# A change to a kernel

A Trainium2 kernel in raw Bass. Each change is traced through the code before it is run; then its result is given, and at the end why.

## The inputs

From the reference program:

~~~python
D_MODEL = 1024
BATCH = 1
SEQ = 512
DEPTH = 1
CHUNK = 64
CONV_CH = 512
CONV_WIDTH = 31
HG_HEADS = 4
HG_DK = 128
HG_DV = 128
HG_WIDTH = HG_HEADS * HG_DK
SB_HEADS = 8
SB_DH = 64
SB_WIDTH = SB_HEADS * SB_DH
N_BRANCH = 3
D_FF = 4 * D_MODEL
QBLK = 128
EPS = 1e-6
IN_SIZES = (CONV_CH, CONV_CH, HG_WIDTH, HG_WIDTH, HG_HEADS * HG_DV, HG_HEADS * HG_DV,
            SB_WIDTH, SB_WIDTH, SB_WIDTH, N_BRANCH * D_MODEL)
D_IN = int(sum(IN_SIZES))
SPLIT_IDX = [int(v) for v in np.cumsum(IN_SIZES)[:-1]]
_first_inputs = first_inputs
_narrow_inputs = first_inputs
DEPTH_2 = 2
N_HEADS = 8
HEAD_DIM = 128
D_ATTN = N_HEADS * HEAD_DIM
Q_BLOCK = 128
FORGET_BIAS = 2.0
D_RNN = D_MODEL
N_RNN_BLOCKS = 16
RNN_BLOCK = D_RNN // N_RNN_BLOCKS
CONV_WIDTH_2 = 4
LRU_C = 8.0
D_FF_2 = 2816
NORM_EPS = 1e-6
N_IN = 3 * D_ATTN + N_HEADS + 2 * D_RNN + 2 * D_MODEL
_drawn_inputs = setup_inputs
def setup_inputs(seed=0):
    out = dict(first_inputs(seed))
    for name, value in second_inputs(seed + 1).items():
        if name != "x":
            out[name + "_2"] = value
    return out
def setup_inputs(seed=0):
    import zlib
    import numpy as np
    out = dict(_drawn_inputs(seed))
    spreads = {}
    factors = {'gate_b': 4.997,
     'conv_ln_b': 3.172,
     'sb_qn_g': 4.384,
     'sb_kn_g': 3.059,
     'ffn1_norm_2': 4.953,
     'mix_norm_2': 4.656,
     'q_norm_2': 8.0,
     'k_norm_2': 8.0,
     'conv_b_2': 2.959,
     'lru_b_a_2': 8.0,
     'lru_b_x_2': 8.0,
     'ffn2_norm_2': 5.709}
    for name, (base, spread) in spreads.items():
        noise = np.random.default_rng([zlib.crc32(name.encode()), seed]).standard_normal(out[name].shape)
        drawn = base * np.exp(spread * noise) if base else spread * noise
        out[name] = __import__('jax').numpy.asarray(drawn.astype(out[name].dtype))
    for name, factor in factors.items():
        out[name] = (out[name] * factor).astype(out[name].dtype)
    return out
~~~

## The kernel

This version passes the check below. Parts that the changes do not touch are left out, as marked.

~~~python
from contextlib import ExitStack, contextmanager
import concourse.bass as bass
from concourse import mybir
F32 = mybir.dt.float32
F32R = mybir.dt.float32r
I8 = mybir.dt.int8
ALU = mybir.AluOpType
ACT = mybir.ActivationFunctionType
AX_X = mybir.AxisListType.X
P = 128
S = 512
D = 1024
KT = D // P
TT = S // P
RING = 3
QUAD = P // 4
WIDE = 4
MODS = 6 * KT
MOD_RING = 8
# ... lines 20 to 27 left out
SB_DH = 64
MLP_CHUNKS = 4 * D // (2 * P)
LAYERS = 2
# ... lines 31 to 46 stand in the diff
    PAR1[_name] = (sum(n for _, n in PAR1.values()), _n)
N_PAR1 = sum(n for _, n in PAR1.values())
PAR2 = {}
# ... lines 50 to 52 left out
    PAR2[_name] = (sum(n for _, n in PAR2.values()), _n)
N_PAR2 = sum(n for _, n in PAR2.values())
class Count:
    def __init__(self):
        self.n = 0
        self.turns = []
        self.ring = 2
        self.shift = 0
    def at(self, more=0):
        value = self.n + more
        for register, per in self.turns:
            value = register * per + value
        return value
    def widen(self):
        self.ring, self.shift = WIDE, (2 - self.n) % WIDE
    def quarter(self, more):
        value = 16 * ((self.n + more) // RING + 1)
        for register, per in self.turns:
            value = register * (16 * per // RING) + value
        return value
class Counts:
    def __init__(self):
        self.a = Count()
        self.act = Count()
        self.arg = Count()
        self.aux = Count()
        self.conv = Count()
        self.cum = Count()
        self.decay = Count()
# ... lines 82 to 87 stand in the diff
        self.hid = Count()
        self.level = Count()
# ... lines 90 to 93 left out
        self.par = Count()
# ... lines 95 to 99 left out
        self.rt = Count()
        self.sc = Count()
        self.scaled = Count()
        self.scan = Count()
        self.spl = Count()
        self.sums = Count()
# ... lines 106 to 110 left out
        self.tiles = Count()
        self.turn = Count()
# ... lines 113 to 119 stand in the diff
                      self.rounded, "rt": self.rt, "sc": self.sc, "scaled": self.scaled, "scan": self.scan, "spl": self.spl, "singles": self.singles, "sq": self.sq, "split": self.split, "sums": self.sums, "squares": self.squares, "t": self.t, "tiles": self.tiles, "turn":
                      self.turn, "units": self.units, "wf": self.wf, "z": self.z}
@contextmanager
def loop(eng, trips, counts, **per):
    before = {k: v.n for k, v in counts.named.items()}
    with eng.Fori(0, trips) as i:
        for name, n in per.items():
            counts.named[name].turns.append((i, n))
        yield i
        went = {k: v.n - before.get(k, 0) for k, v in counts.named.items() if v.n != before.get(k, 0)}
        assert went == {k: n for k, n in per.items() if n}, went
        for name in per:
            counts.named[name].turns.pop()
    for name, n in per.items():
        counts.named[name].n += (trips - 1) * n
def need(eng, sem, value):
    if not isinstance(value, int) or value > 0:
        eng.wait_ge(sem, value)
def build(nc, x_t, c_row, par1, par2, lru, forget, mod_w, first, stream, cum_rows, out_t):
    with ExitStack() as ctx:
        def sb(name, shape, dt=F32):
            return ctx.enter_context(nc.sbuf_tensor(name, shape, dt))
        def sem(name):
            return ctx.enter_context(nc.semaphore(name))
        ps = ctx.enter_context(nc.psum_tensor("ps", [P, 8, S], F32))
        raw = sb("raw", [P, RING, D])
        w_hi = sb("w_hi", [P, RING, D], F32R)
        w_lo = sb("w_lo", [P, RING, D], F32R)
        a_hi, a_lo = sb("a_hi", [P, KT, S], F32R), sb("a_lo", [P, KT, S], F32R)
        b_hi, b_lo = sb("b_hi", [P, KT, S], F32R), sb("b_lo", [P, KT, S], F32R)
        xres = sb("xres", [P, KT, S])
        params = sb("params", [P, max(N_PAR1, N_PAR2)])
# ... lines 152 to 157 left out
        before = sb("before", [P, P])
# ... lines 159 to 161 left out
        sgate = sb("sgate", [P, 2, S])
        row_tile = sb("row_tile", [P, S])
# ... lines 164 to 169 stand in the diff
            for d in dims:
                n *= d
            assert at + n <= ARENA
            flat = arena[:, at:at + n]
            if len(dims) == 1:
                return flat
            names = "abc"[:len(dims)]
            return flat.rearrange(f"p ({' '.join(names)}) -> p {' '.join(names)}", **dict(zip(names, dims)))
        def par(table, name, i=0, n=1):
            at, size = table[name]
            assert i + n <= size
            return params[:, at + i:at + i + n]
# ... lines 182 to 194 left out
        N0 = ARENA - BRANCH - 4 * S
        rt, tt, sq_sum = area(N0, S), area(N0 + S, 2, S), area(N0 + 3 * S, S)
# ... lines 197 to 216 left out
        SB_W = [S - P * j for j in range(TT)]
# ... lines 218 to 236 left out
        HALF = P // 2
        lru_w, xc_turned = area(0, 2, KT, HALF), area(2 * KT * HALF, 2, S)
        assert 2 * KT * HALF + 2 * S <= R0
        XW = TAPS_2 - 1 + S + 1
        xr = area(R0, 2, XW)
# ... lines 242 to 257 left out
        probs = area(T0, 2, S)
# ... lines 259 to 264 stand in the diff
        x_part_loaded = [sem(f"x_part_loaded{i}") for i in range(4)]
        first_loaded = [sem(f"first_loaded{k}") for k in range(KT)]
        masks_ready, c_spread = sem("masks_ready"), sem("c_spread")
        even_squares, pair_squares, first_summed, first_rt, x_scaled, first_ready = (
            sem("even_squares"), sem("pair_squares"), sem("first_summed"), sem("first_rt"), sem("x_scaled"), sem("first_ready"))
        mod_loaded = [sem(f"mod_loaded{i}") for i in range(MOD_RING)]
        late_loaded = [sem(f"late_loaded{i}") for i in range(2)]
        raw_loaded = [sem(f"raw_loaded{i}") for i in range(RING)]
        mod_used, mod_ready, c_ready, consts_ready = sem("mod_used"), sem("mod_ready"), sem("c_ready"), sem("consts_ready")
        hi_ready, lo_ready = sem("hi_ready"), sem("lo_ready")
        tiles_done, act_evacuated, dve_evacuated, aux_evacuated = (
            sem("tiles_done"), sem("act_evacuated"), sem("dve_evacuated"), sem("aux_evacuated"))
# ... lines 277 to 279 left out
        stat_done, rt_ready, normalised = sem("stat_done"), sem("rt_ready"), sem("normalised")
        t_ready, op_rounded, op_ready, hidden_ready = sem("t_ready"), sem("op_rounded"), sem("op_ready"), sem("hidden_ready")
# ... lines 282 to 286 left out
        z_done, z_read, log1p_ready, sp_ready, arg_done, diag_ready, a_ready, sigmoid_ready = (
            sem("z_done"), sem("z_read"), sem("log1p_ready"), sem("sp_ready"), sem("arg_done"), sem("diag_ready"), sem("a_ready"),
            sem("sigmoid_ready"))
        spl_logged, spl_ready = (
            sem("spl_logged"), sem("spl_ready"))
        f_asked, f_logged, cum_ready, cum_stored, cum_spread = (
            sem("f_asked"), sem("f_logged"), sem("cum_ready"), sem("cum_stored"), sem("cum_spread"))
# ... lines 294 to 301 stand in the diff
            def load_x(i):
                sp.dma_start(xres[:, 2 * i:2 * i + 2, :], x_t[:, 2 * i:2 * i + 2, :]).then_inc(x_part_loaded[i], 16)
            sp.dma_start(c_line, c_row).then_inc(c_loaded, 16)
            load_x(0)
            load_x(1)
            sp.dma_start(params[:, 0:N_PAR1], par1).then_inc(par_loaded, 16)
            load_x(2)
            load_x(3)
            def load_mod(n):
                if n >= MOD_RING:
                    sp.wait_ge(mod_used, n + 1 - MOD_RING)
                sp.dma_start(mod_stage[:, n % MOD_RING, :], mod_w[n // 2 if n % 2 else KT + n // 2]).then_inc(mod_loaded[n % MOD_RING], 16)
            def load_raw(s):
                sp.dma_start(raw[:, s, :], stream[s]).then_inc(raw_loaded[s], 16)
            for n in range(MOD_FIRST):
                load_mod(n)
                if n % 2:
# ... lines 319 to 329 stand in the diff
            for s in range(RING):
                sp.wait_ge(raw_loaded[s], 16 * (TURNS + 1))
            sp.wait_ge(out_stored, 16 * KT)
        @block.gpsimd
        def _(pool):
# ... lines 335 to 384 left out
            for m, second in halves:
                pool.affine_select(out=second, in_=second, compare_op=ALU.is_ge, fill=0.0, base=m - 1,
# ... lines 387 to 399 stand in the diff
            def mm3(out, hi, lo, x_hi, x_lo, start, stop):
                pe.matmul(out, lo, x_hi, start=start, stop=False)
                pe.matmul(out, hi, x_lo, start=False, stop=False)
                return pe.matmul(out, hi, x_hi, start=False, stop=stop)
            def unit():
                pe.wait_ge(lo_ready, c.units.at(1))
# ... lines 406 to 418 left out
            OF_A, OF_B = (a_hi, a_lo), (b_hi, b_lo)
            def project(bank, between=None, of=OF_A):
                s = unit()
                x_hi, x_lo = of
# ... lines 423 to 439 left out
            def project_merged():
                x_hi, x_lo = OF_A
                slots, banks, last = [], [], [None, None]
# ... lines 443 to 455 left out
            def project_half(first, after=None, fresh=False):
                s = unit()
                for m in range(2):
                    bank = bank_v()
# ... lines 460 to 464 left out
                                   k == 0, k == 3)
# ... lines 466 to 477 stand in the diff
                            last = mm3(ps[:, bank, :], w_hi[:, s, w], w_lo[:, s, w], a_hi[:, 2 * part + k, :], a_lo[:, 2 * part + k, :],
                                       k == 0, k == 1)
                        tile(last)
# ... lines 481 to 738 left out
            def ffn():
                def up():
                    for bank in (bank_a, bank_a, bank_v, bank_v):
                        project(bank(), of=OF_B)
                c.dve.ring = WIDE
# ... lines 744 to 756 stand in the diff
                need(pe, lru_scanned, c.scan.at(-1))
                pe.wait_ge(rt_ready, c.rt.at(0))
                if pair % 2:
                    pe.wait_ge(dve_evacuated, c.dve.at(0))
# ... lines 761 to 764 left out
                low, high, i_gate = slice(0, HALF), slice(HALF, P), i_gates[pair % 2]
                def quarter(t, rows, turned):
                    cols = rows if not turned else low if rows == high else high
                    out, x = (r_gate, xc_turned) if turned else (i_gate, xc_pairs[:, pair % 2, :, :])
                    return pe.matmul(out[cols, t, :], lru_w[rows, 0 if turned else 1, 2 * pair + t, :], x[rows, t, :], start=True, stop=True)
# ... lines 770 to 775 left out
            def forget_quarters():
                bank = bank_v()
# ... lines 778 to 875 left out
        def _(act):
# ... lines 877 to 882 left out
            def round_unit(slot, loaded):
                act.wait_ge(raw_loaded[slot], loaded)
                act.activation(w_hi[:, slot, :], raw[:, slot, :], ACT.Copy).then_inc(hi_ready, 1)
            def tick(ahead=0):
                need(act, tiles_done, c.tiles.at(ahead))
                round_unit((c.units.n + LEAD) % RING, c.units.quarter(LEAD))
                c.units.n += 1
# ... lines 890 to 904 left out
            def pass_v(n=1):
                c.tiles.n += n
                c.dve.n += n
# ... lines 908 to 1188 left out
            def project_v(n):
                for m in range(n):
                    tick()
                    pass_v()
# ... lines 1193 to 1242 left out
            def load_layer(layer):
                act.wait_ge(op_ready, c.op.at(0))
                act.dma_start(params[:, 0:N_PAR2], par2[layer]).then_inc(par_loaded, 16)
                act.dma_start(arena[:, 0:2 * KT * HALF], lru[layer]).then_inc(lru_loaded, 16)
                act.dma_start(forget_w[:, :, :], forget[layer]).then_inc(forget_loaded, 16)
# ... lines 1248 to 1253 left out
            def down():
                for u in range(2):
                    tick()
                    pass_v(4)
# ... lines 1258 to 1265 left out
            with loop(act, MLP_CHUNKS // 3, c, units=12, tiles=30, act=6, dve=24, hid=6):
                for chunk in range(3):
                    mlp_up()
                    down()
# ... lines 1270 to 1287 stand in the diff
                act.activation(tmp8, tmp8, ACT.Exp, scale=-1.0)
# ... lines 1289 to 1398 left out
            for layer in range(LAYERS):
# ... lines 1400 to 1497 left out
                raw_after_project("ffn2_g")
                gate_tiles(False)
                pass_v()
                project_v(1)
                if layer + 1 < LAYERS:
                    load_layer(layer + 1)
                ffn_chunks()
                if layer + 1 < LAYERS:
                    act.wait_ge(par_loaded, 32 + 16 * (layer + 1))
                    raw_after_down("ffn1_g")
                else:
                    down()
        @block.vector
        def _(dve):
# ... lines 1512 to 1778 left out
            for j in range(CT):
                last = dve.tensor_tensor(conv_out[:, j, :], conv_out[:, j, :], rt, ALU.mult)
# ... lines 1781 to 1862 left out
            def add_tiles(scales, squares=False):
                for m, scale in scales:
                    if squares and m == KT - 1:
                        add_square(m - 1)
                    add_tile(m, scale)
                    if squares and 0 < m < KT - 1:
                        add_square(m - 1)
# ... lines 1870 to 1887 left out
            def hidden(part, m, t):
                n = 2 * part + m
                dve.drain()
                dve.tensor_copy(a_hi[:, n, :], t)
                dve.drain()
                dve.tensor_tensor(a_lo[:, n, :], t, a_hi[:, n, :].bitcast(F32), ALU.subtract).then_inc(hidden_ready, 1)
# ... lines 1894 to 1901 left out
            ffn_out = [(m, 0.5) for m in range(KT)]
            c.dve.ring = WIDE
            mlp_up(0)
            with loop(dve, MLP_CHUNKS // 3, c, tiles=30, act=6, dve=24):
                for chunk in range(3):
                    mlp_up((chunk + 1) % 3)
                    dve.drain()
                    add_tiles(mlp_out)
# ... lines 1910 to 1918 stand in the diff
                    dve.tensor_tensor(y, y, rt, ALU.mult)
                    dve.drain()
                    dve.wait_ge(act_evacuated, c.act.at(m - 1))
# ... lines 1922 to 1935 stand in the diff
                dve.wait_ge(act_evacuated, c.act.at(0))
# ... lines 1937 to 2022 left out
            def queries_keys_values(g, beside):
                for n in range(4):
# ... lines 2025 to 2029 left out
                    if n:
                        done = n - 1
# ... lines 2032 to 2035 left out
                beside(9)
# ... lines 2037 to 2043 stand in the diff
                dve.wait_ge(spl_logged, c.spl.at(1))
# ... lines 2045 to 2074 left out
            def beside_norm(k):
                if k == 0:
                    conv4(0)
                if k in (1, 2):
                    y = v_tile()
                    dve.tensor_tensor(gr[:, 0, k - 1, :], y, rt, ALU.mult).then_inc(dve_evacuated, 1)
# ... lines 2081 to 2083 left out
            for layer in range(LAYERS):
                c.dve.ring = WIDE
# ... lines 2086 to 2092 stand in the diff
                scale_tile()
                scale_tile()
# ... lines 2095 to 2135 left out
                dve.wait_ge(act_evacuated, c.act.at(0))
                gated_split(merged2, attn_gate)
                dve.drain()
                c.dve.widen()
                add_raw([(m, 1.0) for m in range(KT)], "ffn2_g", True)
# ... lines 2141 to 2147 stand in the diff
                else:
                    add_tiles(ffn_out)
            assert c.dve.at(0) == V_TILES, c.dve.n
def kernel(**inputs):
# ... lines 2152 to 2157 left out
    def units(w):
# ... lines 2159 to 2177 left out
    gate = units(cut(4608, 3 * D))
    order = weave((units(cut(0, 512)), 1), (units(cut(512, 512)), 1))
# ... lines 2180 to 2192 left out
    for l in range(LAYERS):
# ... lines 2194 to 2197 left out
        at = 3 * D + HEADS
# ... lines 2199 to 2219 left out
        par2.append(np.concatenate([
            tall(a["ffn1_norm_2"][l]), tall(a["mix_norm_2"][l]), tall(a["ffn2_norm_2"][l]), tall(b[0:D]), tall(b[D:2 * D]),
            tall(b[2 * D:3 * D]), b_f, tall(b[at:at + D]), tall(b[at + D:at + 2 * D]), tall(b[at + 2 * D:at + 3 * D]),
# ... lines 2223 to 2230 stand in the diff
        tall(a["conv_ln_b"]), tall(a["hgrn_lb"]), tall(a["hgrn_norm_g"]), tall(twice(a["sb_qn_g"])), tall(twice(a["sb_kn_g"])),
# ... lines 2232 to 2250 left out
~~~

## The check

Each version is built for the chip and then run in the instruction-level simulator with its race detector on. The run must end, and the outputs must be finite and agree with the reference within bounds. A version can fail by a data race, a semaphore race, a deadlock, NaN or inf, wrong values, a read of memory that it has not written, or a refusal by the build. The simulator fills memory that was never written with NaN and refuses most reads of bytes that still belong to an earlier tile.

## Change 1, to the kernel above

~~~diff
--- before.py
+++ after.py
@@ -31,16 +31,25 @@
 HEADS = 8
 TAPS_2 = 4
 FFN_CHUNKS = 2816 // (2 * P)
+PLAIN = 3
+FAST = FFN_CHUNKS - PLAIN
+GROUP, FAST_UNITS, FAST_TILES = 6, 9, 22
+TOK = S // 2
+PARTS = 2 * 2
 LRU_C = 8.0
 EPS = 1e-6
 NEG = -1e30
 LEVELS = (256, 128, 64, 32, 16, 8, 4, 2, 1)
 STEPS = 8 + 3
-V_TILES = (4 + 4 * 2 * 3 + 8 + 8 * MLP_CHUNKS) + LAYERS * (2 * 10 * FFN_CHUNKS + 5 + 8 + 8 + 8 + 8)
+V_TILES = (4 + 4 * 2 * 3 + 8 + 8 * MLP_CHUNKS) + LAYERS * (2 * 10 * PLAIN + 5 + 8 + 8 + 8 + 8)
 FIRST = 4
-UNITS = (60 - FIRST + 12 + 8 + 64) + LAYERS * (2 * 66 + 16 + 24 + 16 + 16 + 8)
+MIXER = 16 + 24 + 16 + 16 + 8
+SEGMENTS = [(60 - FIRST + 12 + 8 + 64) + 6 * PLAIN - 2] + [2 + MIXER + 6 * PLAIN - 2, 2 + 6 * PLAIN - 2] * LAYERS
+SEGMENTS[-1] = 2
+UNITS = sum(SEGMENTS)
 LEAD = 2
-TURNS = -(-UNITS // RING)
+TURNS = UNITS // RING
+assert UNITS % RING == 0 and len(SEGMENTS) == PARTS + 1
 PAR1 = {}
 for _name, _n in (("mod_b", MODS), ("norm1_g", KT), ("gate_b", 3 * KT), ("conv_w", TAPS * CT), ("conv_b", CT),
                   ("ln_g", CT), ("ln_b", CT), ("lb", HG_HEADS), ("hg_g", 1), ("sbq_g", 1), ("sbk_g", 1), ("norm2_g", KT)):
@@ -82,6 +91,16 @@
         self.dve = Count()
         self.exp = Count()
         self.f = Count()
+        self.fast = Count()
+        self.fast_lo = Count()
+        self.fast_raw = Count()
+        self.gate_sums = Count()
+        self.up_sums = Count()
+        self.gate_ready = Count()
+        self.gate_silu = Count()
+        self.up_read = Count()
+        self.down_read = Count()
+        self.part = Count()
         self.fc = Count()
         self.gates = Count()
         self.gelu = Count()
@@ -113,7 +132,9 @@
         self.units = Count()
         self.wf = Count()
         self.z = Count()
-        self.named = {"a": self.a, "act": self.act, "arg": self.arg, "aux": self.aux, "conv": self.conv, "cum": self.cum,
+        self.named = {"fast": self.fast, "fast_lo": self.fast_lo, "fast_raw": self.fast_raw, "gate_sums": self.gate_sums,
+                      "up_sums": self.up_sums, "gate_ready": self.gate_ready, "gate_silu": self.gate_silu,
+                      "up_read": self.up_read, "down_read": self.down_read, "a": self.a, "act": self.act, "arg": self.arg, "aux": self.aux, "conv": self.conv, "cum": self.cum,
                       "decay": self.decay, "dve": self.dve, "exp": self.exp, "f": self.f, "fc": self.fc, "gates": self.gates, "gelu": self.gelu, "hid":
                       self.hid, "level": self.level, "log": self.log, "lru": self.lru, "mod": self.mod, "op":
                       self.op, "par": self.par, "pr": self.pr, "pv": self.pv, "ready": self.ready, "root": self.root, "rounded":
@@ -164,6 +185,12 @@
         BRANCH = 12 * S
         sq_split = sb("sq_split", [P, 2, S], F32R)
         ARENA = 17016 - 2 * S + BRANCH
+        with ExitStack() as under:
+            def overlay(name, shape, dt=F32R):
+                return under.enter_context(nc.sbuf_tensor(name, shape, dt))
+            overlay("below", [P, 4 * S], F32)
+            q11_hi, t_hi = overlay("q11_hi", [P, 4, TOK]), overlay("t_hi", [P, 4, 4, TOK])
+            q11_lo, t_lo = overlay("q11_lo", [P, 4, TOK]), overlay("t_lo", [P, 4, 4, TOK])
         arena = sb("arena", [P, ARENA])
         def area(at, *dims):
             n = 1
@@ -259,6 +286,13 @@
         probs_t = area(0, TT, S)
         neg_max, den, part_max = area(T0 + 2 * S + 32, 2), area(T0 + 2 * S + 34, 2), area(T0 + 2 * S + 36, 1)
         assert T0 + 2 * S + 64 <= N0
+        fast_own = [area(ARENA - BRANCH + i * D, D) for i in range(3)]
+        gate_s23, up_s23, both_s4 = (area(ARENA - BRANCH + i * D, D) for i in range(3, 6))
+        assert 6 * D <= BRANCH and 4 * S + 2 * 5 * 4 * TOK <= N0
+        FS = 4 * S + 2 * 5 * 4 * TOK
+        assert FS + 6 * TOK <= N0
+        gate_m1, up_m1, gate_u4, up_u4, sum_u2, sum_u3 = (area(FS + i * TOK, TOK) for i in range(6))
+        x_turns = [gate_s23, up_s23, both_s4, area(2 * S, D)]
         neg_cum_f = row_tile[0:HEADS, :]
         f_row, f_abs, f_quads = probs[0:HEADS, 0, :], probs[0:HEADS, 1, :], probs[:, 1, :]
         c_loaded, par_loaded, x_loaded, lru_loaded, out_stored = sem("c_loaded"), sem("par_loaded"), sem("x_loaded"), sem("lru_loaded"), sem("out_stored")
@@ -294,8 +328,27 @@
         gates_done, lru_ready, root_asked, root_ready = sem("gates_done"), sem("lru_ready"), sem("root_asked"), sem("root_ready")
         halves_turned = sem("halves_turned")
         forget_loaded = sem("forget_loaded")
+        fast_loaded = [sem(f"fast_loaded{j}") for j in range(GROUP)]
+        fast_hi, fast_lo, fast_done = sem("fast_hi"), sem("fast_lo"), sem("fast_done")
+        gate_summed, up_summed = sem("gate_summed"), sem("up_summed")
+        gate_ready, gate_silu, up_read, down_read = sem("gate_ready"), sem("gate_silu"), sem("up_read"), sem("down_read")
+        first_copied = sem("first_copied")
+        xn_ready, xn_rounded, turns_made, turns_rounded, turns_ready = (
+            sem("xn_ready"), sem("xn_rounded"), sem("turns_made"), sem("turns_rounded"), sem("turns_ready"))
         scores_done, max_ready, exp_ready, probs_ready, turned, turned_copied = (
             sem("scores_done"), sem("max_ready"), sem("exp_ready"), sem("probs_ready"), sem("turned"), sem("turned_copied"))
+        ENDS = [sum(SEGMENTS[:k + 1]) for k in range(PARTS + 1)]
+        def fast_raw(part):
+            base = ENDS[part] % RING
+            return fast_own + [raw[:, (base + j) % RING, :] for j in range(3)]
+        def fast_units(part):
+            g1, g2, u1, u2, d1, d2 = fast_raw(part)
+            return [g1, g2, gate_s23, u1, u2, up_s23, both_s4, d1, d2]
+        def fast_banks(part):
+            return [2 + (FAST_BANK[part] + i) % WIDE for i in range(4)]
+        FAST_BANK = (0, 0, 2, 0)
+        UP_BANKS = [0, 1, 6, 7]
+        DOWN_ORDER = (2, 3, 1, 0, 1, 0, 2, 3)
         block = ctx.enter_context(nc.Block())
         @block.sync
         def _(sp):
@@ -319,11 +372,48 @@
                     sp.dma_start(first_w[:, n // 2, :], first[n // 2]).then_inc(first_loaded[n // 2], 16)
             for s in range(RING):
                 load_raw(s)
-            with sp.Fori(1, TURNS + 1) as i:
-                for s in range(RING):
-                    sp.wait_ge(lo_ready, i * RING + (s + 1 - RING))
-                    sp.dma_start(raw[:, s, :], stream[bass.ds(i * RING + s, 1)].rearrange("o p n -> p (o n)")
-                                 ).then_inc(raw_loaded[s], 16)
+            def load_run(begin, end, past):
+                n = begin
+                while n < end:
+                    turns = (end - n) // RING
+                    if n % RING == 0 and turns:
+                        with sp.Fori(n // RING, n // RING + turns) as i:
+                            for s in range(RING):
+                                sp.wait_ge(lo_ready, i * RING + (s + 1 - RING))
+                                sp.dma_start(raw[:, s, :], stream[bass.ds(i * RING + (s + past), 1)].rearrange("o p n -> p (o n)")
+                                             ).then_inc(raw_loaded[s], 16)
+                        n += turns * RING
+                    else:
+                        sp.wait_ge(lo_ready, n + 1 - RING)
+                        sp.dma_start(raw[:, n % RING, :], stream[n + past]).then_inc(raw_loaded[n % RING], 16)
+                        n += 1
+            def load_groups(part):
+                to, at, done = fast_raw(part), ENDS[part] + part * FAST * GROUP, part * FAST * FAST_UNITS
+                for j in range(GROUP):
+                    if j >= 3:
+                        sp.wait_ge(lo_ready, ENDS[part] + j - 5)
+                    sp.dma_start(to[j], stream[at + j]).then_inc(fast_loaded[j], 16)
+                with sp.Fori(1, FAST) as i:
+                    for j, unit in enumerate((2, 2, 5, 5, 7, 8)):
+                        sp.wait_ge(fast_lo, i * FAST_UNITS + (done - FAST_UNITS + unit + 1))
+                        sp.dma_start(to[j], stream[bass.ds(i * GROUP + (at + j), 1)].rearrange("o p n -> p (o n)")
+                                     ).then_inc(fast_loaded[j], 16)
+            for part in range(PARTS):
+                past = part * FAST * GROUP
+                begin = RING
+                if part:
+                    begin = ENDS[part - 1] + RING
+                    for j in range(RING):
+                        sp.wait_ge(fast_lo, part * FAST * FAST_UNITS - 2 + j)
+                        n = ENDS[part - 1] + j
+                        sp.dma_start(raw[:, n % RING, :], stream[n + past]).then_inc(raw_loaded[n % RING], 16)
+                load_run(begin, ENDS[part], past)
+                load_groups(part)
+            for j in range(RING):
+                sp.wait_ge(fast_lo, PARTS * FAST * FAST_UNITS - 2 + j)
+                n = ENDS[PARTS - 1] + j
+                sp.dma_start(raw[:, n % RING, :], stream[n + PARTS * FAST * GROUP]).then_inc(raw_loaded[n % RING], 16)
+            load_run(ENDS[PARTS - 1] + RING, UNITS + RING, PARTS * FAST * GROUP)
             for m in range(KT):
                 sp.wait_ge(dve_evacuated, V_TILES - KT + m + 1)
                 sp.dma_start(out_t[:, m, :], xres[:, m, :]).then_inc(out_stored, 16)
@@ -387,13 +477,43 @@
                                    pattern=[[2 * m, P // (2 * m)], [0, m]], channel_multiplier=-1)
             pool.drain()
             pool.memset(cols[:, 127:128], 0.0).then_inc(masks_ready, 1)
-            with pool.Fori(0, TURNS) as i:
-                for s in range(RING):
-                    pool.wait_ge(hi_ready, i * RING + (s + 1))
-                    for q in range(4):
-                        part = slice(q * 2 * P, (q + 1) * 2 * P)
-                        last = pool.tensor_tensor(w_lo[:, s, part], raw[:, s, part], w_hi[:, s, part].bitcast(F32), ALU.subtract)
-                    last.then_inc(lo_ready, 1)
+            def low(to, of, hi):
+                for q in range(4):
+                    at = slice(q * 2 * P, (q + 1) * 2 * P)
+                    last = pool.tensor_tensor(to[:, at], of[:, at], hi[:, at].bitcast(F32), ALU.subtract)
+                return last
+            def low_run(first, end):
+                n = first
+                while n < end:
+                    turns = (end - n) // RING
+                    if n % RING == 0 and turns:
+                        with pool.Fori(n // RING, n // RING + turns) as i:
+                            for s in range(RING):
+                                pool.wait_ge(hi_ready, i * RING + (s + 1))
+                                low(w_lo[:, s, :], raw[:, s, :], w_hi[:, s, :]).then_inc(lo_ready, 1)
+                        n += turns * RING
+                    else:
+                        s = n % RING
+                        pool.wait_ge(hi_ready, n + 1)
+                        low(w_lo[:, s, :], raw[:, s, :], w_hi[:, s, :]).then_inc(lo_ready, 1)
+                        n += 1
+            def low_turns(part, k):
+                pool.wait_ge(turns_rounded, part * 4 + k + 1)
+                flat = [v[:, k, :, :].rearrange("p a b -> p (a b)") for v in (t_lo, t_hi)]
+                low(flat[0], x_turns[k], flat[1]).then_inc(turns_ready, 1)
+            n = 0
+            for part in range(PARTS):
+                end = ENDS[part]
+                for stop, k in ((end - 5, 0), (end - 2, 1), (end - 1, 2), (end, 3)):
+                    low_run(n, stop)
+                    low_turns(part, k)
+                    n = stop
+                with pool.Fori(0, FAST) as i:
+                    for j, of in enumerate(fast_units(part)):
+                        s = (end + j) % RING
+                        pool.wait_ge(fast_hi, i * FAST_UNITS + (part * FAST * FAST_UNITS + j + 1))
+                        low(w_lo[:, s, :], of, w_hi[:, s, :]).then_inc(fast_lo, 1)
+            low_run(n, UNITS)
         @block.tensor
         def _(pe):
             c = Counts()
@@ -466,12 +586,13 @@
                     tile(last)
                     if after:
                         after(m)
-            def down(part):
+            def down(part, beside=lambda m: None):
                 pe.wait_ge(hidden_ready, c.hid.at(2))
                 c.hid.n += 2
-                for _ in range(2):
+                for u in range(2):
                     s = unit()
                     for m in range(4):
+                        beside(4 * u + m)
                         bank = bank_v()
                         for k in range(2):
                             w = slice(k * 4 * P + m * P, k * 4 * P + m * P + P)
@@ -744,13 +865,90 @@
                 project_fresh(bank_a(), bank_a(), of=OF_B)
                 project(bank_v(), split_stats, OF_B)
                 project(bank_v(), of=OF_B)
-                with loop(pe, FFN_CHUNKS // 2, c, units=12, tiles=24, act=4, dve=20, hid=4):
+                for chunk in range(1, PLAIN):
                     up()
-                    down(0)
-                    up()
-                    down(1)
-                down(0)
+                    down((chunk - 1) % 2)
+                c.part.n += 1
+                pe.wait_ge(turns_ready, 4 * c.part.n)
+                fast_chunk(True)
+                with loop(pe, FAST - 1, c, fast_lo=FAST_UNITS, gate_silu=2, up_read=2, down_read=8, hid=2):
+                    fast_chunk(False)
+                def banks_read(m):
+                    if m in (0, 2, 3):
+                        pe.wait_ge(down_read, c.down_read.at({0: -2, 2: -1, 3: 0}[m]))
+                down(1, banks_read)
                 c.dve.ring = 2
+            def fast_product(out, j, half, operand):
+                pe.wait_ge(fast_lo, c.fast_lo.at(j + 1))
+                s = (c.units.n + j) % RING
+                for k in range(4):
+                    w = slice(half * 4 * P + k * P, half * 4 * P + k * P + P)
+                    x_hi, x_lo = operand(k)
+                    last = mm3(out, w_hi[:, s, w], w_lo[:, s, w], x_hi, x_lo, k == 0, k == 3)
+                last.then_inc(fast_done, 1)
+            def x_1a(k):
+                return q11_hi[:, k, :], q11_lo[:, k, :]
+            def x_2a(k):
+                return a_hi[:, 4 + k, 0:TOK], a_lo[:, 4 + k, 0:TOK]
+            def x_2b(k):
+                return a_hi[:, 4 + k, TOK:S], a_lo[:, 4 + k, TOK:S]
+            def turn(n):
+                return lambda k: (t_hi[:, k, n, :], t_lo[:, k, n, :])
+            t_1, t_3, t_4, t_2 = (turn(n) for n in range(4))
+            def fast_chunk(first):
+                left, right = slice(0, TOK), slice(TOK, S)
+                gate_banks = fast_banks(c.part.n - 1)
+                assert (c.dve.n + c.dve.shift) % WIDE == FAST_BANK[c.part.n - 1]
+                for banks, j in ((gate_banks, 0), (UP_BANKS, 3)):
+                    x, z, y, w = banks
+                    gate = j == 0
+                    def free(plain, fast):
+                        if not gate:
+                            return
+                        if first:
+                            pe.wait_ge(dve_evacuated, c.dve.at(plain))
+                        else:
+                            pe.wait_ge(down_read, c.down_read.at(fast))
+                    if not gate:
+                        if first:
+                            pe.wait_ge(act_evacuated, c.act.at(0))
+                            pe.wait_ge(rt_ready, c.rt.at(0))
+                            need(pe, up_read, c.up_read.at(0))
+                        else:
+                            pe.wait_ge(up_read, c.up_read.at(0))
+                    free(-3, -2)
+                    fast_product(ps[:, x, left], j, 0, x_1a)
+                    free(-2, -3)
+                    fast_product(ps[:, z, left], j, 1, x_2a)
+                    free(-1, -1)
+                    fast_product(ps[:, y, right], j + 1, 0, t_1)
+                    fast_product(ps[:, y, left], j + 1, 1, t_4)
+                    fast_product(ps[:, z, right], j + 2, 0, t_2)
+                    free(0, 0)
+                    fast_product(ps[:, w, left], j + 2, 1, t_3)
+                for half, banks in enumerate((gate_banks, UP_BANKS)):
+                    pe.wait_ge(first_copied, c.gate_silu.at(1 + half))
+                    fast_product(ps[:, banks[0], right], 6, half, x_2b)
+                pe.wait_ge(hidden_ready, c.hid.at(2))
+                for m in range(8):
+                    if m in (0, 2):
+                        pe.wait_ge(gate_silu, c.gate_silu.at(1 + m // 2))
+                    if m in (4, 5):
+                        pe.wait_ge(down_read, c.down_read.at(m - 1))
+                    if m in (6, 7):
+                        pe.wait_ge(down_read, c.down_read.at(m - 5))
+                    j, bank = 7 + m // 4, gate_banks[DOWN_ORDER[m]]
+                    pe.wait_ge(fast_lo, c.fast_lo.at(j + 1))
+                    s = (c.units.n + j) % RING
+                    for k in range(2):
+                        at = slice(k * 4 * P + m % 4 * P, k * 4 * P + m % 4 * P + P)
+                        last = mm3(ps[:, bank, :], w_hi[:, s, at], w_lo[:, s, at], a_hi[:, k, :], a_lo[:, k, :], k == 0, k == 1)
+                    last.then_inc(fast_done, 1)
+                c.fast_lo.n += FAST_UNITS
+                c.gate_silu.n += 2
+                c.up_read.n += 2
+                c.down_read.n += 8
+                c.hid.n += 2
             def lru_gates(pair):
                 pe.wait_ge(conv_ready, c.conv.at(1))
                 need(pe, lru_ready, c.scan.at(0))
@@ -1270,18 +1468,89 @@
             act.wait_ge(par_loaded, 32)
             raw_after_down("ffn1_g")
             c.conv.n += 1
-            def gate_tiles(ticks):
+            def gate_tiles(ticks, beside=lambda m: None):
                 for m in range(2):
                     if ticks:
                         tick()
+                    beside(m)
                     need(act, dve_evacuated, c.dve.at(0))
                     evacuate_scaled(sgate[:, m, :], ACT.Silu)
+            def round_xn(k):
+                act.wait_ge(xn_ready, 4 * c.part.n + k + 1)
+                act.activation(q11_hi[:, k, :], x_turns[k][:, 0:TOK], ACT.Copy)
+                act.activation(a_hi[:, 4 + k, :], x_turns[k][:, S:2 * S], ACT.Copy).then_inc(xn_rounded, 1)
+            def round_turns(k):
+                act.wait_ge(turns_made, 4 * c.part.n + k + 1)
+                act.activation(t_hi[:, k, :, :].rearrange("p a b -> p (a b)"), x_turns[k], ACT.Copy).then_inc(turns_rounded, 1)
+            def fast_round(j, chunk):
+                raw_at = {0: 0, 1: 1, 3: 2, 4: 3, 7: 4, 8: 5}
+                if j in raw_at:
+                    act.wait_ge(fast_loaded[raw_at[j]], c.fast_raw.at(16 * chunk + 16))
+                if j in (1, 2, 6):
+                    act.wait_ge(gate_summed, c.gate_sums.at(4 * chunk + {1: 2, 2: 4, 6: 4}[j]))
+                if j in (4, 5, 6):
+                    act.wait_ge(up_summed, c.up_sums.at(4 * chunk + {4: 2, 5: 4, 6: 4}[j]))
+                slot = (ENDS[c.part.n] + j) % RING
+                act.activation(w_hi[:, slot, :], fast_units(c.part.n)[j], ACT.Copy).then_inc(fast_hi, 1)
+            def fast_silu(m):
+                bank = fast_banks(c.part.n)[2 * m]
+                act.wait_ge(gate_ready, c.gate_ready.at(2 - m))
+                act.activation(sgate[:, m, :], ps[:, bank, :], ACT.Silu).then_inc(gate_silu, 1)
+                table[0] = "evicted"
+            def copy_first(bank, to):
+                act.activation(to, ps[:, bank, 0:TOK], ACT.Copy).then_inc(first_copied, 1)
+            def fast_chunk(last):
+                for j in range(3, FAST_UNITS):
+                    act.wait_ge(fast_done, c.fast.at(2 * (j - 2)))
+                    fast_round(j, 0)
+                    if j == 4:
+                        act.wait_ge(hidden_ready, c.hid.at(0))
+                        copy_first(fast_banks(c.part.n)[0], gate_m1)
+                    if j == 6:
+                        fast_silu(1)
+                        copy_first(UP_BANKS[0], up_m1)
+                fast_silu(0)
+                for j, tiles in enumerate((14, 18, 22)):
+                    act.wait_ge(fast_done, c.fast.at(tiles))
+                    if not last:
+                        fast_round(j, 1)
+                    elif j < LEAD:
+                        round_unit((c.units.n + j) % RING, c.units.quarter(j))
+                c.fast.n += FAST_TILES
+                c.fast_raw.n += 16
+                c.gate_sums.n += 4
+                c.up_sums.n += 4
+                c.gate_ready.n += 2
+                c.hid.n += 2
             def ffn_chunks():
-                with loop(act, FFN_CHUNKS // 2, c, units=12, tiles=24, act=4, dve=20, scaled=4):
-                    for half in range(2):
-                        gate_tiles(True)
-                        project_v(2)
-                        down()
+                def first_chunk(m):
+                    round_xn(2 * m)
+                    round_xn(2 * m + 1)
+                gate_tiles(True, first_chunk)
+                tick()
+                round_turns(0)
+                pass_v()
+                tick()
+                pass_v()
+                down()
+                gate_tiles(True, lambda m: round_turns(1 + m))
+                tick()
+                round_turns(3)
+                pass_v()
+                tick()
+                pass_v()
+                for u in range(2):
+                    need(act, tiles_done, c.tiles.at(0))
+                    fast_round(u, 0)
+                    c.units.n += 1
+                    pass_v(4)
+                act.wait_ge(tiles_done, c.tiles.at(0))
+                fast_round(2, 0)
+                c.hid.n += 2 * PLAIN
+                with loop(act, FAST - 1, c, fast=FAST_TILES, fast_raw=16, gate_sums=4, up_sums=4, gate_ready=2, hid=2):
+                    fast_chunk(False)
+                fast_chunk(True)
+                c.part.n += 1
             def decay_rates():
                 act.activation(tmp8, par(PAR2, "lam", 0, KT), ACT.Abs)
                 act.drain()
@@ -1910,9 +2179,11 @@
             dve.wait_ge(par_loaded, 32)
             dve.drain()
             add_raw(mlp_out, "ffn1_g", False)
-            def ffn_up(half):
+            def ffn_up(half, beside=lambda n: None):
                 scale_tile()
+                beside(0)
                 scale_tile()
+                beside(1)
                 for m in range(2):
                     dve.drain()
                     y = v_tile()
@@ -1922,14 +2193,135 @@
                     t = tt[:, m, :]
                     dve.tensor_tensor(t, sgate[:, m, :], y, ALU.mult).then_inc(dve_evacuated, 1)
                     hidden(half, m, t)
-            def ffn_chunks():
-                with loop(dve, FFN_CHUNKS // 2, c, tiles=24, act=4, dve=20):
-                    for half in (1, 0):
-                        ffn_up(half)
+                    beside(2 + m)
+            def normalise_x(g, k):
+                for i in range(2):
+                    last = dve.scalar_tensor_tensor(x_turns[k][:, i * S:i * S + S], xres[:, 4 * i + k, :], par(PAR2, g, 4 * i + k), rt,
+                                                    ALU.mult, ALU.mult)
+                last.then_inc(xn_ready, 1)
+            def make_turns(k):
+                x_1a, x_1b, x_2a, x_2b = (x_turns[k][:, i * TOK:i * TOK + TOK] for i in range(4))
+                dve.wait_ge(xn_rounded, 4 * c.part.n + k + 1)
+                dve.tensor_tensor(q11_lo[:, k, :], x_1a, q11_hi[:, k, :].bitcast(F32), ALU.subtract)
+                dve.tensor_tensor(a_lo[:, 4 + k, :], x_turns[k][:, S:2 * S], a_hi[:, 4 + k, :].bitcast(F32), ALU.subtract)
+                dve.drain()
+                dve.tensor_tensor(x_1a, x_1b, x_1a, ALU.subtract)
+                dve.drain()
+                dve.tensor_tensor(x_1b, x_2b, x_1b, ALU.subtract)
+                dve.drain()
+                dve.tensor_tensor(x_2b, x_2b, x_1a, ALU.subtract)
+                dve.drain()
+                dve.tensor_tensor(x_2a, x_2a, x_2b, ALU.subtract).then_inc(turns_made, 1)
+            def sums(kind, first, end, chunk):
+                gate = kind == "gate"
+                raws = fast_raw(c.part.n)
+                one, two = raws[0:2] if gate else raws[2:4]
+                s23, s4 = (gate_s23, both_s4[:, 0:S]) if gate else (up_s23, both_s4[:, S:2 * S])
+                summed = gate_summed if gate else up_summed
+                for n in range(first, end):
+                    dve.drain()
+                    if n == 0:
+                        for j in (0, 1) if gate else (2, 3):
+                            dve.wait_ge(fast_loaded[j], c.fast_raw.at(16 * chunk + 16))
+                        if chunk:
+                            dve.wait_ge(fast_lo, c.fast_lo.at(3 if gate else 6))
+                        dve.tensor_tensor(s23[:, S:2 * S], one[:, 0:S], two[:, 0:S], ALU.subtract).then_inc(summed, 1)
+                    if n == 1:
+                        dve.tensor_tensor(two[:, 0:S], two[:, 0:S], two[:, S:2 * S], ALU.add).then_inc(summed, 1)
+                    if n == 2:
+                        dve.tensor_tensor(s23[:, 0:S], two[:, 0:S], one[:, 0:S], ALU.subtract).then_inc(summed, 1)
+                    if n == 3:
+                        if chunk:
+                            dve.wait_ge(fast_lo, c.fast_lo.at(7))
+                        dve.tensor_tensor(s4, one[:, S:2 * S], s23[:, 0:S], ALU.subtract).then_inc(summed, 1)
+            def blocks(banks):
+                return [[ps[:, b, h * TOK:h * TOK + TOK] for h in range(2)] for b in banks]
+            def combine(banks, tiles, copied, m1, u4):
+                x, z, y, w = blocks(banks)
+                dve.wait_ge(first_copied, c.gate_silu.at(copied))
+                dve.wait_ge(fast_done, c.fast.at(tiles))
+                dve.tensor_tensor(sum_u2, m1, z[1], ALU.add)
+                dve.drain()
+                dve.tensor_tensor(sum_u3, sum_u2, w[0], ALU.add)
+                dve.tensor_tensor(u4, sum_u2, y[1], ALU.add)
+                dve.drain()
+                dve.tensor_tensor(y[0], sum_u3, y[0], ALU.add)
+                return dve.tensor_tensor(y[1], sum_u3, y[1], ALU.add)
+            def combine_last(banks, tiles, m1, u4):
+                x, z = blocks(banks)[0:2]
+                dve.drain()
+                dve.wait_ge(fast_done, c.fast.at(tiles))
+                dve.tensor_tensor(x[0], m1, z[0], ALU.add)
+                return dve.tensor_tensor(x[1], u4, x[1], ALU.add)
+            def fast_down(m):
+                bank, (k, scale) = fast_banks(c.part.n)[DOWN_ORDER[m]], ffn_out[m]
+                dve.wait_ge(fast_done, c.fast.at(15 + m))
+                dve.scalar_tensor_tensor(xres[:, k, :], ps[:, bank, :], scale, xres[:, k, :], ALU.mult, ALU.add).then_inc(down_read, 1)
+            def fast_hidden(half, m):
+                if m == 0:
+                    dve.wait_ge(gate_silu, c.gate_silu.at(2))
+                t = tt[:, m, :]
+                dve.tensor_tensor(t, sgate[:, m, :], ps[:, UP_BANKS[2 * m], :], ALU.mult).then_inc(up_read, 1)
+                hidden(half, m, t)
+            def fast_chunk(last):
+                gate_banks = fast_banks(c.part.n)
+                assert (c.dve.n + c.dve.shift) % WIDE == FAST_BANK[c.part.n]
+                combine(gate_banks, 6, 1, gate_m1, gate_u4).then_inc(gate_ready, 1)
+                if not last:
+                    sums("gate", 0, 3, 1)
+                combine(UP_BANKS, 12, 2, up_m1, up_u4)
+                combine_last(gate_banks, 13, gate_m1, gate_u4).then_inc(gate_ready, 1)
+                combine_last(UP_BANKS, 14, up_m1, up_u4)
+                if not last:
+                    sums("gate", 3, 4, 1)
+                for m in range(8):
+                    fast_down(m)
+                    if last and m in (1, 4):
                         dve.drain()
-                        add_tiles(ffn_out)
+                        fast_hidden(1, m // 4)
+                dve.drain()
+                if not last:
+                    for m in range(2):
+                        fast_hidden(0, m)
+                    sums("up", 0, 4, 1)
+                dve.drain()
+                c.fast.n += FAST_TILES
+                c.fast_raw.n += 16
+                c.fast_lo.n += FAST_UNITS
+                c.gate_silu.n += 2
+            def ffn_chunks(g):
+                def first_beside(n):
+                    if n == 0:
+                        normalise_x(g, 2)
+                        normalise_x(g, 3)
+                    if n == 1:
+                        make_turns(0)
+                normalise_x(g, 0)
+                normalise_x(g, 1)
+                ffn_up(1, first_beside)
+                dve.drain()
+                add_tiles(ffn_out)
+                make_turns(1)
+                def second_beside(n):
+                    if n < 2:
+                        make_turns(2 + n)
+                    if n == 2:
+                        dve.wait_ge(turns_ready, 4 * c.part.n + 1)
+                        sums("gate", 0, 2, 0)
+                    if n == 3:
+                        sums("gate", 2, 3, 0)
+                ffn_up(0, second_beside)
+                dve.drain()
+                add_tiles(ffn_out)
                 dve.memset(cols[:, 126:127], 0.0).then_inc(normalised, 1)
-                dve.drain()
+                dve.wait_ge(turns_ready, 4 * c.part.n + 4)
+                sums("gate", 3, 4, 0)
+                sums("up", 0, 4, 0)
+                dve.drain()
+                with loop(dve, FAST - 1, c, fast=FAST_TILES, fast_raw=16, fast_lo=FAST_UNITS, gate_silu=2):
+                    fast_chunk(False)
+                fast_chunk(True)
+                c.part.n += 1
             def conv4(pair):
                 xc = xc_pairs[:, pair % 2, :, :]
                 dve.drain()
@@ -2037,7 +2429,6 @@
                 beside(10)
                 pass_a()
             def layer_columns(layer):
-                dve.memset(xr[:, :, 0:TAPS_2 - 1], 0.0)
                 dve.wait_ge(forget_loaded, 16 * (layer + 1))
                 for k in range(KT):
                     dve.tensor_scalar(forget_w[:, k, :], forget_w[:, k, :], par(PAR2, "mix_g", k), None, ALU.mult)
@@ -2086,7 +2477,8 @@
                 take_rt()
                 ffn_up(0)
                 layer_columns(layer)
-                ffn_chunks()
+                ffn_chunks("ffn1_g")
+                dve.memset(xr[:, :, 0:TAPS_2 - 1], 0.0)
                 add_raw(ffn_out, "mix_g", False)
                 c.dve.ring = 2
                 take_rt()
@@ -2141,7 +2533,7 @@
                 c.dve.ring = WIDE
                 take_rt()
                 ffn_up(0)
-                ffn_chunks()
+                ffn_chunks("ffn2_g")
                 if layer + 1 < LAYERS:
                     dve.wait_ge(par_loaded, 32 + 16 * (layer + 1))
                     add_raw(ffn_out, "ffn1_g", False)
@@ -2223,8 +2615,8 @@
             tall(b[at + 3 * D:at + 4 * D]), tall(a["q_norm_2"][l]), tall(a["k_norm_2"][l]), tall(a["conv_w_2"][l]),
             tall(a["conv_b_2"][l]), tall(a["lru_b_a_2"][l]), tall(a["lru_b_x_2"][l]), tall(a["lru_lambda_2"][l])], axis=1))
     early, order = order[:FIRST], order[FIRST:]
-    assert len(order) == UNITS
-    order += [np.zeros((P, D), np.float32)] * (RING * (TURNS + 1) - UNITS)
+    assert len(order) == UNITS + PARTS * FAST * GROUP
+    order += [np.zeros((P, D), np.float32)] * RING
     twice = lambda v: np.concatenate([v, v], axis=1)
     par1 = np.concatenate([
         tall(a["mod_b"]), tall(a["norm1_g"]), tall(a["gate_b"]), tall(a["conv_w"]), tall(a["conv_b"]), tall(a["conv_ln_g"]),
~~~

### Trace

1. The hunks, in order.
- Constants: `PLAIN`, `FAST`, `SEGMENTS`, `UNITS`, `V_TILES`, `TURNS`.
- `Counts`: new counters.
- Overlays `q11_hi`, `t_hi`, `q11_lo`, `t_lo` on arena bytes.
- Areas `fast_own`, `gate_s23`, `up_s23`, `both_s4`, `x_turns`, and six 256-column scratch areas.
- New semaphores and bank tables.
- SP: `load_run` and `load_groups`, on `raw` and `fast_own`.
- Pool: `low_run`, `low_turns` and fast low parts.
- PE: `down(beside)` and `fast_chunk`, on banks 0, 1, 6, 7 and four banks from `fast_banks`.
- ACT: `round_xn`, `round_turns`, `fast_round` and a new `ffn_chunks`.
- DVE: `normalise_x`, `make_turns`, `sums`, `combine`, `fast_down`, `ffn_chunks(g)`; the memset of `xr` moves later.
- Host: stream length and padding.

2. Constants. FFN_CHUNKS = 11, so FAST = 8. SEGMENTS = [156, 98, 18, 98, 2], sum 372, divisible by 3; ENDS = 156, 254, 272, 370, 372. A chunk's 9 fast units are also a multiple of 3, so slots `(end + j) % RING` repeat every chunk. The asserts hold.

3. Space. ARENA = 17016 - 1024 + 6144 = 22136; N0 = 22136 - 6144 - 2048 = 13944. The overlays occupy columns 2048 to 12288, and FS + 1536 = 13824 fits below N0. `lru_w` keeps columns 0 to 1024. `x_turns[3]` takes 1024 to 2048, where `xc_turned` lives, which is idle in the FFN. `xr` starts at R0 >= 2048, under the overlays or scratch, and its memset now follows `ffn_chunks`. The arena is the next allocation after the overlays close, so it should start where `below` did.

4. SP slots. Does a group overwrite a raw slot still being read? Part 0, j = 3 writes raw slot 0 after `lo_ready` >= 154, and the last user is unit 153, the 154th. j = 4 needs 155 and j = 5 needs 156. Fori i = 1, j = 0 waits fast_lo 3; the last trip, i = 7, waits 66. After part 0 the slot reloads wait for fast_lo 70, 71, 72, matching units 6, 7 and 8 for the raw slots holding u2, d1, d2. Closed.

5. Weights against the operand rotation. `one` = [A11, A12], `two` = [A21, A22]. `sums` gives S3 = A11 - A21 first, then S1 in place, S2 = S1 - A11, S4 = A12 - S2. `make_turns` leaves [T1, T3, -T4, T2], with T1 = B12 - B11, T3 = B22 - B12, T2 = B22 - T1. This matches `t_1, t_3, t_4, t_2`. `combine` then forms U3 - P4 and U3 + P5, and `combine_last` forms P1 + P2 and U4 + P3. The algebra is right.

6. PSUM. Does DVE or ACT meet PE in one bank? `copy_first` reads bank x, and PE waits for `first_copied` before writing its right half. That product's start clears bits for the bank, not data, as the Trainium skill's PSUM page says, so the finished left half stays. `combine` waits for 6 (gate) and 12 (up) products; `combine_last` waits for 13 and 14. `fast_silu(1)` waits gate_ready 1 and `fast_silu(0)` gate_ready 2. Each DVE instruction takes one PSUM tensor input. No collision shows.

7. Is there a cycle in part 0? ACT rounds j = 3 at fast_done 2, j = 4 at 4, j = 5 at 6, j = 6 at 8, j = 7 at 10 and j = 8 at 12, then next units at 14, 18 and 22. PE products 1 to 6 use units 0 to 2, 7 to 12 use units 3 to 5, and 13 and 14 use unit 6. DVE needs first_copied 1, which ACT gives after j = 4, and first_copied 2 after `fast_silu(1)`, which needs only gate_ready 1. No cycle appears. A middle chunk replaces the plain waits with `up_read` and `down_read`; the last one skips the next sums and hands ACT back to `round_unit`.

8. Setup hand-offs. `normalise_x` for k = 0, 1 precedes `ffn_up(1)`; k = 2, 3 come in its first beside. ACT's `round_xn` waits xn_ready, and `make_turns` waits xn_rounded before overwriting. Pool waits turns_rounded; `sums("gate", 0, 2, 0)`, which writes `gate_s23`, waits turns_ready 1, and the later sums wait 4. Closed.

9. The new operand of `normalise_x` is `par(PAR2, g, 4 * i + k)`, a pointer scalar in `params`. Who owns those bytes then? For g = "ffn1_g" in layer 0, this layer's table is loaded and DVE has waited `par_loaded` 32. For g = "ffn2_g" in layer 0, ACT runs, unchanged:
`if layer + 1 < LAYERS: load_layer(layer + 1)` and then `ffn_chunks()`.
`load_layer` is `act.wait_ge(op_ready, c.op.at(0))` followed by `act.dma_start(params[:, 0:N_PAR2], par2[layer]).then_inc(par_loaded, 16)`. So the DMA of layer 1's table over all of PAR2 is issued before ACT enters the second FFN's chunks.

10. Could `op_ready` order the new reads before that DMA? ACT waits only for operands already counted before the chunks. DVE's order in ffn2 is `add_raw(..., "ffn2_g", True)`, `take_rt()`, `ffn_up(0)`, `ffn_chunks("ffn2_g")`, and inside the last `normalise_x(g, 0)` to `normalise_x(g, 3)`. The new reads signal `xn_ready`, but ACT waits on it only in `round_xn`, inside its own `ffn_chunks`, after the DMA was issued. Hence no wait orders those reads before the write.

11. Could the reverse order hold? DVE's printed `par_loaded` wait for 32 + 16 * (layer + 1) stands after `ffn_chunks("ffn2_g")`. So the reads are not ordered after the DMA either, and layer 1's gains would be wrong for layer 0's FFN anyway. Before the change the gain was folded in by `add_raw`, before ACT's `op_ready` gate; the rewritten FFN re-reads the gain later. This is an unordered DMA write against DVE reads of `params`, in part 1. Layer 1's ffn2 issues no load and is free of it.

12. Ranking. Part 0 shows neither a cycle nor a collision in the printed lines. The first fault met is the layer 0 ffn2 one: `params` written by the DMA while `normalise_x` reads it. Its lack of ordering holds on every schedule. Wrong gains would be the consequence if the race went unnoticed, but the detector is on, so the forecast is a data race.

Verdict before the run: it fails with a data race (chance of passing: 4 in 100).

### Result

The version failed with a data race.

~~~text
RaceCondition: Single-core race (core 0)
READ(params) without proper synchronization with prior op WRITE(params) that updates par_loaded to 48, but this READ only waited on par_loaded >= 32. The prior op is SDMA packets on HWDGE queue of Activation (qActDynamicHW) engines 0,1,2,3,4,5,6,7,8,9,10,11,12,13,14,15 (#47 on engine 0).
Prior Instruction I-16866 : ACT DMACopy wait:S[op_ready]>=92 out=[dt.float32@params_set:[[231, 128], [1, 147]]] in=[dt.float32@in_par2_set+18816:[[147, 128], [1, 147]]] queue=qActDynamicHW mode=Copy oob_is_err=True cce_op=AluOpType.bypass single_packet=False ant_dge_precooked=True  update:S[par_loaded]+=16
Current Instruction I-21214 : DVE TensorScalarPtr out=[dt.float32@arena_set+19064:[[22136, 128], [1, 512]]] in=[dt.float32@xres_set:[[4096, 128], [1, 512]], dt.float32@params_set+16:[[231, 128], [1, 1]], dt.float32@arena_set+13944:[[22136, 128], [1, 512]]] op0=AluOpType.mult reverse0=False op1=AluOpType.mult reverse1=False apply_transpose=False is_tensor_scalar_addr=False is_scalar_tensor_tensor=True is_tensor_tensor_scan=False negate_second_output=False 
~~~

## Trying a fix

Steps 9 to 11 found it: ACT's I-16866, layer 1's `params` DMA, waits only for `op_ready` >= 92 and takes `par_loaded` to 48, while DVE's I-21214, `normalise_x` at `params` + 16, waited 32. The repair issues `load_layer` after ACT's four `xn_ready` waits.

~~~diff
--- before.py
+++ after.py
@@ -1523,9 +1523,10 @@
                 c.gate_ready.n += 2
                 c.hid.n += 2
-            def ffn_chunks():
+            def ffn_chunks(then=lambda: None):
                 def first_chunk(m):
                     round_xn(2 * m)
                     round_xn(2 * m + 1)
                 gate_tiles(True, first_chunk)
+                then()
                 tick()
                 round_turns(0)
@@ -1770,6 +1771,7 @@
                 project_v(1)
                 if layer + 1 < LAYERS:
-                    load_layer(layer + 1)
-                ffn_chunks()
+                    ffn_chunks(lambda: load_layer(layer + 1))
+                else:
+                    ffn_chunks()
                 if layer + 1 < LAYERS:
                     act.wait_ge(par_loaded, 32 + 16 * (layer + 1))
~~~

`round_xn(3)` waits for the part's fourth `xn_ready`, so all gain reads precede the DMA. The printed chunk code leaves `c.op` alone, so `op_ready` >= 92 should remain. DVE needs `par_loaded` 48 only after its chunks, so no cycle appears. The `lru` load covers arena columns 0 to 1024, clear of `x_turns[3]` at 1024. Parts 1 to 3, not reached before, could hide another fault in shifted slots or banks. Chance of passing: 77 in 100.

The patched version passed the check.

The pass confirms the fault and the cure: the gain reads now precede the DMA through `xn_ready`. The patched version was not run on a chip. The patch also moves the `lru` and `forget_w` loads behind the first `gate_tiles`. That `op_ready` still covers the table's other readers rests partly on left-out lines and on the pass. The forecast's "Parts 1 to 3, not reached before" is wrong for the start of part 1: the message's `normalise_x` belongs to it.

## Why change 1 failed

The deciding rule comes from the code and the message; the Trainium skill's overview agrees that engines order only through semaphores. Before the change, the chunks read no gains from `params`, so the `op_ready` wait could cover the table's earlier readers, likely `add_raw`. A chip could be harmed too (not run): once that wait has passed, nothing holds the DMA back for the new reads, and layer 1's gains could reach layer 0's FFN.

The trace in hindsight. Steps 9 and 10 decided it. Step 4 is false in "the last trip, i = 7, waits 66": for j = 0 it is 7 * 9 + (0 - 9 + 2 + 1) = 57. Step 8 is too broad in "the later sums wait 4": `sums("gate", 2, 3, 0)` comes under the wait for `turns_ready` 1, and only `sums("gate", 3, 4, 0)` and the up sums follow the wait for 4. Step 11's remark that `add_raw` folded the gain in "before ACT's `op_ready` gate" rests on a body left out. Step 3's placement of the overlays over the arena rests on allocator behaviour ("should start where `below` did"). The patched version's pass shows no further fault in the simulator for steps 4 to 8, but settles nothing about the chip.

To carry over. When a rewrite makes an engine read a parameter table later than before, find the DMA that reloads that table for the next layer. Check that its issuing engine first waits on a semaphore raised after the last new read.
